# A change to a kernel

A Trainium2 kernel in raw Bass. Each change is traced through the code before it is run; then its result is given, and at the end why.

## The inputs

From the reference program:

~~~python
D_MODEL = 1024
BATCH = 1
SEQ = 1024
DEPTH = 2
POOL_WINDOWS = (2, 4, 8, 16)
N_POOL_GROUPS = 4
POOL_GROUP = D_MODEL // N_POOL_GROUPS
HEAD_DIM = 64
N_HEADS = D_MODEL // HEAD_DIM
N_KV_HEADS = 4
GROUP_SIZE = N_HEADS // N_KV_HEADS
N_BRANCH = 3
CMP_LEN = 32
CMP_STRIDE = 16
CMP_HIDDEN = 4 * HEAD_DIM
SLC_LEN = 64
N_SEL = 4
WINDOW = 256
Q_BLOCK = 128
FORCED_SCORE = 1.0e4
N_BUCKETS = 32
MAX_DISTANCE = 128
D_FF = (7 * D_MODEL) // 2
N_EXPERTS = 8
TOP_K = 2
EPS = 1e-6
NEG = -1e30
TINY = 1e-30
kernel_name = "yoco_pool_nsa_moe_hybrid"
_drawn_inputs = setup_inputs
def setup_inputs(seed: int = 0) -> dict:
    key = jax.random.key(seed)
    ks = iter(jax.random.split(key, 32))
    f32 = jnp.float32
    def nrm(shape, fan_in):
        return jax.random.normal(next(ks), shape, f32) * (fan_in ** -0.5)
    def gain(shape):
        return 1.0 + 0.05 * jax.random.normal(next(ks), shape, f32)
    n_a = DEPTH // 2
    n_b = DEPTH - n_a
    n_dense = (DEPTH + 1) // 2
    n_moe = DEPTH // 2
    HD = N_HEADS * HEAD_DIM
    return {
        "x": jax.random.normal(next(ks), (BATCH, SEQ, D_MODEL), f32),
        "rel_bias": 0.5 * jax.random.normal(next(ks), (N_BUCKETS, N_HEADS), f32),
        "norm_mix": gain((DEPTH, D_MODEL)),
        "norm_ffn": gain((DEPTH, D_MODEL)),
        "pool_w": nrm((n_a, N_POOL_GROUPS, POOL_GROUP, POOL_GROUP), POOL_GROUP),
        "pool_scale": gain((n_a, D_MODEL)),
        "norm_kv": gain((D_MODEL,)),
        "w_kv": nrm((D_MODEL, 2 * N_BRANCH * N_KV_HEADS * HEAD_DIM), D_MODEL),
        "g_k": gain((N_BRANCH, HEAD_DIM)),
        "cmp_pos": 0.1 * jax.random.normal(next(ks), (2, CMP_LEN, HEAD_DIM), f32),
        "cmp_w1": nrm((2, CMP_LEN * HEAD_DIM, CMP_HIDDEN), CMP_LEN * HEAD_DIM),
        "cmp_w2": nrm((2, CMP_HIDDEN, HEAD_DIM), CMP_HIDDEN),
        "w_qg": nrm((n_b, D_MODEL, HD + N_BRANCH * N_HEADS), D_MODEL),
        "g_q": gain((n_b, HEAD_DIM)),
        "w_o": nrm((n_b, HD, D_MODEL), HD),
        "ffn_wg": nrm((n_dense, D_MODEL, D_FF), D_MODEL),
        "ffn_wu": nrm((n_dense, D_MODEL, D_FF), D_MODEL),
        "ffn_wd": nrm((n_dense, D_FF, D_MODEL), D_FF),
        "router": nrm((n_moe, D_MODEL, N_EXPERTS), D_MODEL),
        "moe_wg": nrm((n_moe, N_EXPERTS, D_MODEL, D_FF), D_MODEL),
        "moe_wu": nrm((n_moe, N_EXPERTS, D_MODEL, D_FF), D_MODEL),
        "moe_wd": nrm((n_moe, N_EXPERTS, D_FF, D_MODEL), D_FF),
    }
def setup_inputs(seed=0):
    import zlib
    import numpy as np
    out = dict(_drawn_inputs(seed))
    spreads = {}
    factors = {'norm_kv': 2.702, 'g_k': 4.384, 'g_q': 4.023}
    for name, (base, spread) in spreads.items():
        noise = np.random.default_rng([zlib.crc32(name.encode()), seed]).standard_normal(out[name].shape)
        drawn = base * np.exp(spread * noise) if base else spread * noise
        out[name] = __import__('jax').numpy.asarray(drawn.astype(out[name].dtype))
    for name, factor in factors.items():
        out[name] = (out[name] * factor).astype(out[name].dtype)
    return out
~~~

## The kernel

This version passes the check below. Parts that the changes do not touch are left out, as marked.

~~~python
import concourse.bass as bass
from concourse import mybir
from contextlib import ExitStack, contextmanager
F32, F32R, I32, U32 = mybir.dt.float32, mybir.dt.float32r, mybir.dt.int32, mybir.dt.uint32
ALU, ACT, AX = mybir.AluOpType, mybir.ActivationFunctionType, mybir.AxisListType
SEQ, TILES, EPS = 1024, 8, 1e-6
N_GRP, GRP = 4, 256
N_EXP = 8
N_HEADS, N_KV, DH = 16, 4, 64
N_BUCKETS = 32
NEG, LOWEST = -1e30, -3.0e38
NEAR, CB = 384, 120
VEC = NEAR + 16 * 128
MAX_JOBS, JOB_COUNT_AT, WIDTH_ENDS_AT, WIDTH_COUNTS_AT = 13, 56, 56, 62
JOB_WIDTHS, LONGEST, RECORD_WORDS = (128, 224, 256, 320, 352, 384), 3, 68
# ... lines 16 to 21 left out
def phase_semaphores(nc):
    taken = []
    def new(name):
        taken.append(nc.alloc_semaphore(name))
# ... lines 26 to 29 left out
P = 128
D = 1024
KT = D // P
FF = 3584
MT = FF // P
GROUP = 2
# ... lines 36 to 38 left out
SEGMENTS = 7
def swiglu_jobs(nc, name, wgu, wd, jobs, n_jobs, gather, put, stores, last_base, ident, widths, row_weights):
    CAP = -(-max(widths) // P)
    with ExitStack() as ctx:
        new_semaphore = ctx.enter_context(phase_semaphores(nc))
        def sb(n, shape, dt=F32):
            return ctx.enter_context(nc.sbuf_tensor(f"{name}_{n}", shape, dt))
        def sem(n):
            return new_semaphore(f"{name}_{n}")
        stage, gu_raw = sb("stage", [P, CAP, D]), [sb(f"gu_raw{r}", [P, 2 * D]) for r in range(4)]
        s_gu_loaded = [sem(f"gu_loaded{r}") for r in range(4)]
# ... lines 50 to 55 left out
        wd_raw = [sb(f"wd_raw{s}", [P, GROUP, D]) for s in range(2)]
# ... lines 57 to 59 left out
        hid = [sb(f"hid{s}", [P, CAP * P]) for s in range(2)]
# ... lines 61 to 67 left out
        s_wd_loaded = [sem(f"wd_loaded{s}") for s in range(2)]
# ... lines 69 to 97 left out
        def each_width(eng, body):
            for c in reversed(range(len(widths))):
# ... lines 100 to 102 left out
                with eng.Else():
                    end = eng.value_load(jobs[0:1, WIDTH_ENDS_AT + c:WIDTH_ENDS_AT + c + 1], min_val=0, max_val=MAX_JOBS)
                    first = 0
                    if c + 1 < len(widths):
                        first = eng.value_load(jobs[0:1, WIDTH_ENDS_AT + c + 1:WIDTH_ENDS_AT + c + 2], min_val=0, max_val=MAX_JOBS)
# ... lines 108 to 111 left out
        def _(sp):
# ... lines 113 to 119 left out
            def load_down(ws, j, q, b):
                sp.wait_ge(s_wd_lo, j * NG + q + 1)
                src = wd[bass.ds((ws * NG + q) * GROUP * P, GROUP * P), :]
                sp.dma_start(wd_raw[b][:, :, :], src.rearrange("(a p) d -> p a d", p=P)).then_inc(s_wd_loaded[b], 16)
            first = source(0)
# ... lines 125 to 173 left out
        def _(act):
# ... lines 175 to 186 left out
            def one_job(j, W):
                def job(W):
# ... lines 189 to 215 left out
                    def turned(m, q, s, b):
# ... lines 217 to 237 left out
        def _(dve):
# ... lines 239 to 255 left out
            def one_job(j, W):
                def job(W):
                    tiles = -(-W // P)
                    unit = 12 // tiles
                    def product(N, s):
                        dve.wait_ge(s_silu, N + 1)
                        dve.wait_ge(s_gu, N + 3)
                        dve.tensor_tensor(hid[s][:, 0:W], act_gate[s][:, 0:W],
                                          gate_ps[s][:, W:2 * W] if W == P else up_ps[s][:, 0:W], ALU.mult).then_inc(s_hid, 1)
# ... lines 265 to 316 left out
        def _(pe):
# ... lines 318 to 328 left out
            def one_job(j, W):
                def job(W):
                    tiles = -(-W // P)
                    unit = 12 // tiles
                    def gate_up(n, s):
                        N = j * MT + n
# ... lines 335 to 358 left out
                    def turn_hidden(n, s):
                        N = j * MT + n
# ... lines 361 to 407 left out
        self.eng, self.sem, self.base, self.n = eng, sem, base, 0
# ... lines 409 to 412 left out
def row_rstd(pool, chain, rstd, sums, width, minus_half):
    chain.step(pool.tensor_scalar(rstd, sums, 1.0 / width, EPS, ALU.mult, ALU.add))
# ... lines 415 to 422 left out
    tile(TILES - 1, 1)
def begun(i, n):
# ... lines 425 to 431 stand in the diff
        new_semaphore = ctx.enter_context(phase_semaphores(nc))
        def sb(n, shape, dt=F32):
            return ctx.enter_context(nc.sbuf_tensor(f"pool_{n}", shape, dt))
        def sem(n):
            return new_semaphore(f"pool_{n}")
# ... lines 437 to 448 left out
        d_ps = [ctx.enter_context(nc.psum_tensor(f"pool_d{s}", [P, KT, P], F32)) for s in range(2)]
        y_ps = [ctx.enter_context(nc.psum_tensor(f"pool_y{s}", [P, D], F32)) for s in range(2)]
        s_x = [sem(f"x{i}") for i in range(TILES)]
        s_band, s_g_mix, s_w, s_g_scale, s_g_ffn = (sem(n) for n in ("band", "g_mix", "w", "g_scale", "g_ffn"))
# ... lines 453 to 459 stand in the diff
        spans = [(a, min(a + 512, VEC)) for a in range(0, VEC, 512)]
        vec_ps = [d_ps[n // 2][:, 4 * (n % 2):4 * (n % 2) + 4, :].rearrange("p c n -> p (c n)") for n in range(4)] + [y_ps[0][:, 0:512]]
# ... lines 462 to 464 left out
        def _(sp):
            sp.dma_start(xt[0][:, :], rows(x, 0)).then_inc(s_x[0], 16)
            sp.dma_start(g_mix[:, :], broadcast_rows(gain_mix, D)).then_inc(s_g_mix, 16)
            sp.dma_start(band[:, :, :, :], bands).then_inc(s_band, 16)
            sp.dma_start(xt[1][:, :], rows(x, 1)).then_inc(s_x[1], 16)
            sp.dma_start(w[:, :, :, :], pool_w.rearrange("g (k p) d -> p g k d", p=P)).then_inc(s_w, 16)
            sp.dma_start(xt[2][:, :], rows(x, 2)).then_inc(s_x[2], 16)
            sp.dma_start(g_scale[:, :], broadcast_rows(pool_scale, D)).then_inc(s_g_scale, 16)
            sp.dma_start(g_ffn[:, :], broadcast_rows(gain_ffn, D)).then_inc(s_g_ffn, 16)
# ... lines 474 to 540 left out
        def _(dve):
# ... lines 542 to 547 left out
                dve.scalar_tensor_tensor(out=xh[i % 4][:, :], in0=xt[i][:, :], scalar=rs_x[:, i:i + 1], in1=g_mix[:, :],
                                         op0=ALU.mult, op1=ALU.mult).then_inc(s_xh, 1)
            def normed_mid(i):
# ... lines 551 to 556 stand in the diff
            dve.wait_ge(s_g_ffn, 16)
            for i in range(TILES):
                if i + 2 < TILES:
# ... lines 560 to 565 left out
                if i >= 3:
                    dve.wait_ge(s_hf, i - 2)
                    dve.wait_ge(s_mid_out[i % 3], 16 * (i // 3))
                Chain(dve, s_scaled, i).step(dve.tensor_tensor(mid[i % 3][:, :], y_ps[i % 2][:, :], g_scale[:, :], ALU.mult))
# ... lines 570 to 576 stand in the diff
                pe.wait_ge(s_xh, i + 1)
                if i >= 2:
                    pe.wait_ge(s_diff, i - 1)
# ... lines 580 to 602 left out
                mix(i)
            pe.wait_ge(s_table, 32)
            pe.wait_ge(s_neg, 1)
# ... lines 606 to 617 stand in the diff
    CHUNKS = 7 * SEGMENTS
    with ExitStack() as ctx:
        new_semaphore = ctx.enter_context(phase_semaphores(nc))
        def sb(stack, n, shape, dt=F32):
# ... lines 622 to 652 stand in the diff
        s_hid_out = [sem(f"hid_out{s}") for s in range(2)]
        s_raw = [sem(f"raw{r}") for r in range(4)]
        s_hi, s_lo, s_chunk, s_bank, s_taken, s_y = (sem(n) for n in ("hi_done", "lo_done", "chunk", "bank", "taken", "y_made"))
        block = ctx.enter_context(nc.Block())
        def weights(n, p):
            if p in SUM_NO:
                return w_sum[p][:, :]
# ... lines 660 to 669 stand in the diff
            return {p: ps[3 * (j % 2) + b] for b, of in enumerate(((1, 2), (6, 7, 4), (5, 3))) for p in of}
        def down_banks(n):
            return [ps[b] for b in ((0, 1, 2, 6), (3, 4, 5, 7))[n % 2]]
        def pair_stored(eng, q):
            eng.wait_ge(s_hid_out[q % 2], 48 * (q // 2 + 1))
        hid_rows = hid_parts.rearrange("(a c p) (h n) -> c h p a n", a=7, c=SEGMENTS, n=W)
        wd_rows = wd_parts.rearrange("(a c p) (h n) -> c h p a n", a=4, c=SEGMENTS, n=W)
        @block.sync
        def _(sp):
            def load_gate_up(n):
                for p in (1, 2, 4):
                    sp.wait_ge(s_wlo[p], n - 1)
                sp.wait_ge(s_sum, 4 * (n - 1))
                sp.dma_start(gu_raw[n % 2], wgu[n * P:(n + 1) * P, :]).then_inc(s_gu_loaded[n % 2], 16)
            def load_down(q):
                if q:
                    sp.wait_ge(s_wd_sum, 4 * q)
                else:
                    sp.wait_ge(s_turned, 28)
                sp.dma_start(wd_raw, wd[2 * q * P:(2 * q + 2) * P, :].rearrange("(a p) (h n) -> p a h n", p=P, n=W)).then_inc(s_wd_loaded, 16)
            def store_down_sums(q):
                sp.wait_ge(s_wd_sum, 4 * q + 4)
                sp.dma_start(wd_rows[q // 2, q % 2], wd_sum).then_inc(s_wd_out, 16)
# ... lines 693 to 699 left out
            def load_chunk(x):
# ... lines 701 to 713 left out
                sp.dma_start(a_raw[r][:, :, :], hid_parts[(a * SEGMENTS + c) * P:(a * SEGMENTS + c + 1) * P, :]
                             .rearrange("p (h n) -> p h n", n=W)).then_inc(s_raw[r], 16)
                if p <= 3:
                    odd, half = {1: (0, 0), 2: (1, 0), 3: (1, 1)}[p]
                    of = wd[4 * c * P:4 * (c + 1) * P, half * W:(half + 1) * W].rearrange("(h e p) n -> e p h n", h=2, e=2)[odd]
                else:
                    sp.wait_ge(s_wd_out, 16 * PAIRS)
                    t = (5, 6, 7, 4).index(p)
                    of = wd_parts[(t * SEGMENTS + c) * P:(t * SEGMENTS + c + 1) * P, :].rearrange("p (h n) -> p h n", n=W)
                sp.dma_start(b_raw[r][:, :, :], of).then_inc(s_raw[r], 16)
            load_down(0)
            for j in range(MT):
                if j + 2 < MT:
                    load_gate_up(j + 2)
                if j % 2 == 0 and j:
                    store_hidden(j // 2 - 1)
                if j % 2:
                    store_down_sums(j // 2)
                    if j // 2 + 1 < PAIRS:
                        load_down(j // 2 + 1)
            for x in range(4):
                load_chunk(x)
            store_hidden(PAIRS - 1)
            for x in range(4, CHUNKS):
                load_chunk(x)
            sp.wait_ge(s_y_first, 16 * TILES)
# ... lines 740 to 782 stand in the diff
                    pool.dma_start(y[(first + t) * P:(first + t + 1) * P, half * W:(half + 1) * W], of[:, t, :]).then_inc(done, 16)
            store_y(0, y_11, 0, 0, s_y_first)
            store_y(1, y_22, 4, 1, s_y_last)
            store_y(2, y_12, 0, 1, s_y_first)
            store_y(3, y_sum, 4, 0, s_y_last)
        @block.scalar
        def _(act):
            def rows_hi(kind):
                for u, p, i in units()[4 * kind:4 * kind + 4]:
                    act.wait_ge(s_turned, u + 1)
                    act.copy(h_hi[p][:, :, i * P:(i + 1) * P], turn_bank(u)).then_inc(s_h_hi, 1)
            def weights_hi(n, p):
                if n:
                    act.wait_ge(s_done[p], n)
                if p in SUM_NO:
                    act.wait_ge(s_sum, 4 * n + SUM_NO[p])
                else:
                    act.wait_ge(s_gu_loaded[n % 2], 16 * (n // 2 + 1))
                act.copy(w_hi[p][:, :, :].rearrange("p k n -> p (k n)"), weights(n, p)).then_inc(s_whi[p], 1)
            def take_p1(j):
                act.wait_ge(s_done[1], j + 1)
                if j:
                    act.wait_ge(s_hid_1, j)
                act.copy(up_1[:, :], banks(j)[1][:, :]).then_inc(s_r1, 1)
            def first_gate(j):
                act.wait_ge(s_done[2], j + 1)
                if j:
                    act.wait_ge(s_hid_1, j)
                act.activation(act_1[:, :], banks(j)[1][:, :], ACT.Silu).then_inc(s_act_1, 1)
            def last_gate(j):
                act.wait_ge(s_gate_2, j + 1)
                act.activation(gate_2[:, :], gate_2[:, :], ACT.Silu).then_inc(s_act_2, 1)
            def chunk_hi(x):
                z, r = x % 3, x % 4
                act.wait_ge(s_raw[r], 32 * (x // 4 + 1))
                if x < 3:
                    act.wait_ge(s_done[(5, 7, 2)[z]], MT)
# ... lines 820 to 824 left out
                        act.wait_ge(s_chunk, (SEGMENTS - 1) * n + c + 1)
                act.copy(a_hi[z][:, :, :], a_raw[r][:, :, :]).then_inc(s_hi, 1)
# ... lines 827 to 845 stand in the diff
                    take_p1(j)
                if more:
                    weights_hi(j + 1, 1)
                    weights_hi(j + 1, 6)
                    weights_hi(j + 1, 5)
                    weights_hi(j + 1, 7)
                else:
                    chunk_hi(0)
                first_gate(j)
                if more:
                    weights_hi(j + 1, 2)
                    weights_hi(j + 1, 4)
                else:
                    chunk_hi(1)
                last_gate(j)
                if more:
                    weights_hi(j + 1, 3)
            for x in range(2, CHUNKS):
                chunk_hi(x)
        @block.vector
        def _(dve):
            def rows_lo(kind):
                for u, p, i in units()[4 * kind:4 * kind + 4]:
                    dve.wait_ge(s_h_hi, u + 1)
                    part = (slice(None), slice(None), slice(i * P, (i + 1) * P))
                    dve.tensor_tensor(h_lo[p][part], turn_bank(u), h_hi[p][part], ALU.subtract).then_inc(s_h_lo, 1)
            def weights_lo(n, p):
                dve.wait_ge(s_whi[p], n + 1)
                dve.tensor_tensor(w_lo[p][:, :, :].rearrange("p k n -> p (k n)"), weights(n, p),
                                  w_hi[p][:, :, :].rearrange("p k n -> p (k n)"), ALU.subtract).then_inc(s_wlo[p], 1)
            def sums(n, which):
                a11, a12, a21, a22 = (gu_raw[n % 2][:, at * W:(at + 1) * W] for at in range(4))
                if 1 in which:
                    dve.wait_ge(s_gu_loaded[n % 2], 16 * (n // 2 + 1))
                    dve.tensor_tensor(w_sum[5][:, :], a21, a22, ALU.add).then_inc(s_sum, 1)
                    dve.wait_ge(s_sum, 4 * n + 1)
                    dve.tensor_tensor(w_sum[6][:, :], w_sum[5][:, :], a11, ALU.subtract).then_inc(s_sum, 1)
                if 3 in which:
                    dve.tensor_tensor(w_sum[7][:, :], a11, a21, ALU.subtract).then_inc(s_sum, 1)
                    dve.wait_ge(s_sum, 4 * n + 2)
                    dve.tensor_tensor(w_sum[3][:, :], a12, w_sum[6][:, :], ALU.subtract).then_inc(s_sum, 1)
            def take_p6(j):
                if j:
                    dve.wait_ge(s_hid_2, j)
                dve.wait_ge(s_r1, j + 1)
                dve.wait_ge(s_done[6], j + 1)
                dve.tensor_tensor(gate_2[:, :], banks(j)[6][:, :], up_1[:, :], ALU.add).then_inc(s_u2, 1)
# ... lines 893 to 895 left out
            def take_p5(j):
                dve.wait_ge(s_done[5], j + 1)
                dve.wait_ge(s_u3, j + 1)
                dve.tensor_tensor(up_2[:, :], banks(j)[5][:, :], up_2[:, :], ALU.add).then_inc(s_up_2, 1)
            def take_p4(j):
                dve.wait_ge(s_done[4], j + 1)
                dve.tensor_tensor(up_1[:, :], banks(j)[4][:, :], up_1[:, :], ALU.add).then_inc(s_up_1, 1)
            def take_p3(j):
                dve.wait_ge(s_done[3], j + 1)
                dve.tensor_tensor(gate_2[:, :], banks(j)[3][:, :], gate_2[:, :], ALU.add).then_inc(s_gate_2, 1)
            def first_hidden(j):
                dve.wait_ge(s_act_1, j + 1)
                dve.wait_ge(s_up_1, j + 1)
                if j % 2 == 0 and j:
                    dve.wait_ge(s_hid_sum, 2 * j)
                    pair_stored(dve, j // 2 - 1)
                dve.tensor_tensor(hid[:, j % 2, 0, :], act_1[:, :], up_1[:, :], ALU.mult).then_inc(s_hid_1, 1)
            def last_hidden(j):
# ... lines 914 to 919 stand in the diff
                dve.tensor_tensor(a_lo[z][:, :, :], a_raw[r][:, :, :], a_hi[z][:, :, :], ALU.subtract)
                dve.wait_ge(s_hi, 2 * x + 2)
                dve.tensor_tensor(b_lo[z][:, :, :], b_raw[r][:, :, :], b_hi[z][:, :, :], ALU.subtract).then_inc(s_lo, 1)
            def take_sums(n):
                if n == 0:
                    pair_stored(dve, PAIRS - 2)
                    pair_stored(dve, PAIRS - 1)
                    dve.wait_ge(s_wd_out, 16 * PAIRS)
                for t in range(4):
# ... lines 929 to 936 left out
                    elif DOWN[n] == 6:
                        dve.tensor_tensor(y_sum[:, t, :], out, y_sum[:, t, :], ALU.add).then_inc(s_taken, 1)
                    elif DOWN[n] == 5:
                        dve.tensor_tensor(y_12[:, t, :], out, y_sum[:, t, :], ALU.add).then_inc(s_taken, 1)
                    elif DOWN[n] == 7:
                        dve.tensor_tensor(y_22[:, t, :], out, y_12[:, t, :], ALU.add).then_inc(s_y, 1)
                        dve.tensor_tensor(y_sum[:, t, :], out, y_sum[:, t, :], ALU.add).then_inc(s_taken, 1)
                    elif DOWN[n] == 3:
                        dve.tensor_tensor(y_12[:, t, :], out, y_12[:, t, :], ALU.add).then_inc(s_taken, 1)
                        dve.wait_ge(s_taken, 4 * n + t + 1)
                        dve.sem_inc(s_y, 1)
                    else:
# ... lines 949 to 969 stand in the diff
                    sums(j + 1, (1,))
                    weights_lo(j + 1, 1)
# ... lines 972 to 987 stand in the diff
                    weights_lo(j + 1, 4)
# ... lines 989 to 997 stand in the diff
                if c == 2 and n:
                    take_sums(n - 1)
            take_sums(6)
        @block.tensor
        def _(pe):
            def turn(kind):
# ... lines 1004 to 1018 stand in the diff
                    pe.wait_ge({1: s_act_1, 6: s_up_1, 5: s_gate_2}[p], j - 1)
                if not opens:
                    pe.wait_ge({2: s_r1, 7: s_u2, 4: s_u3, 3: s_up_2}[p], j + 1)
                for k in range(HK):
                    pe.matmul(bank[:, :], w_hi[p][:, k, :], h_hi[p][:, k, :], start=(opens and k == 0), stop=False, skip_group_check=True)
                    pe.matmul(bank[:, :], w_hi[p][:, k, :], h_lo[p][:, k, :], start=False, stop=False, skip_group_check=True)
                    last = pe.matmul(bank[:, :], w_lo[p][:, k, :], h_hi[p][:, k, :], start=False, stop=(k == HK - 1), skip_group_check=True)
                last.then_inc(s_done[p], 1)
            def down(x):
# ... lines 1028 to 1030 left out
                if c == 0 and n < 2:
                    for taken in (s_act_1, s_up_1, s_gate_2):
                        pe.wait_ge(taken, MT - 1 + n)
                elif c == 0:
                    pe.wait_ge(s_taken, 4 * (n - 1))
                last_chunk = c == SEGMENTS - 1
                for t, a in [(t, a) for t in range(4) for a in range(2)] if last_chunk else [(t, a) for a in range(2) for t in range(4)]:
                    out, rows = down_banks(n)[t][:, :], slice(t * P, (t + 1) * P)
                    stop = last_chunk and a == 1
                    pe.matmul(out, a_hi[z][:, a, rows], b_hi[z][:, a, :], start=(c == 0 and a == 0), stop=False)
                    pe.matmul(out, a_hi[z][:, a, rows], b_lo[z][:, a, :], start=False, stop=False)
                    last = pe.matmul(out, a_lo[z][:, a, rows], b_hi[z][:, a, :], start=False, stop=stop)
                    if stop:
                        last.then_inc(s_bank, 1)
# ... lines 1045 to 1063 stand in the diff
def project_heads(nc, x_mid, y_ffn, w_kvq, w_gate, chunk_gains, k_gain, ident, x1, qkv, kt_dram, qt_dram, gates, raw, w_lo1,
                  side_loads, late_loads, first_sum, s_x_first, s_raw_first, s_y_last):
    C, NC = 512, 5
    HK = KT // 2
    NG3 = 3 * N_HEADS
    STEPS, HEAD_STEPS = NC * TILES, range(TILES, NC * TILES)
    with ExitStack() as ctx:
        new_semaphore = ctx.enter_context(phase_semaphores(nc))
        def sb(n, shape, dt=F32):
            return ctx.enter_context(nc.sbuf_tensor(f"kvq_{n}", shape, dt))
        def sem(n):
            return new_semaphore(f"kvq_{n}")
        work = [first_sum[:, 0:D], sb("work1", [P, D])[:, :], first_sum[:, D:2 * D], sb("work3", [P, D])[:, :]]
        xt_hi, xt_lo = sb("xt_hi", [P, KT, SEQ], F32R), sb("xt_lo", [P, KT, SEQ], F32R)
        w_hi = [sb(f"hi{s}", [P, KT, C], F32R) for s in range(2)]
        w_lo = [sb("lo0", [P, KT, C], F32R), w_lo1]
        at, bt = work[0:2], work[2:4]
# ... lines 1081 to 1092 left out
        t_ps = [ctx.enter_context(nc.psum_tensor(f"kvq_t{s}", [P, KT, P], F32)) for s in range(2)]
        s_gain, s_kg, s_gate_w, s_half, s_seen, s_side = (sem(n) for n in ("gain", "kg", "gate_w", "half", "seen", "side"))
# ... lines 1095 to 1097 left out
        s_whi, s_wlo, s_mm, s_free, s_out_made = (sem(n) for n in ("whi", "wlo", "mm", "free", "out_made"))
        s_ot = [sem(f"ot{s}") for s in range(2)]
        s_hsq, s_hsum, s_hrs, s_scaled, s_norm, s_hhi, s_hlo, s_htr, s_tout_made = (
            sem(n) for n in ("head_sq", "head_sum", "head_rs", "scaled", "norm", "head_hi", "head_lo", "head_tr", "tout_made"))
        s_tout = [sem(f"tout{s}") for s in range(2)]
        s_pool, s_late = sem("pool"), sem("late")
# ... lines 1104 to 1295 left out
        def _(dve):
# ... lines 1297 to 1328 left out
            def scale_heads(n):
# ... lines 1330 to 1332 left out
                last = dve.tensor_tensor(nrm_heads(s, heads), acc[n % 4][:, 0:heads * DH].rearrange("p (h d) -> p h d", d=DH),
# ... lines 1334 to 1470 left out
def compress_keys(nc, zrow, first_w1, pos, w1, w2, kc_gain, ident, kct, vc, gates, load_q):
    NBL = 64
    with ExitStack() as ctx:
        new_semaphore = ctx.enter_context(phase_semaphores(nc))
        def sb(n, shape, dt=F32):
            return ctx.enter_context(nc.sbuf_tensor(f"cmp_{n}", shape, dt))
        def sem(n):
            return new_semaphore(f"cmp_{n}")
# ... lines 1479 to 1495 left out
        s_const, s_half, s_zero = sem("const"), sem("half"), sem("zero")
        s_tr, s_zt, s_blk, s_h, s_hid, s_o, s_fin = (sem(n) for n in ("tr", "zt", "blk", "h", "hid", "o", "fin"))
        s_chain, s_pool, s_ss, s_rs, s_norm, s_st, s_ktr = (
            sem(n) for n in ("chain", "pool", "ss", "rs", "norm", "st", "ktr"))
# ... lines 1500 to 1502 left out
        turned = [t_ps[g // 2][:, (g % 2) * NBL:(g % 2 + 1) * NBL] for g in range(N_KV)]
# ... lines 1504 to 1628 left out
    first, last = (P * min(n, parts - 4) // (parts - 4) for n in (part, part + 1))
# ... lines 1630 to 1643 left out
        def sb(n, shape, dt=F32):
            return ctx.enter_context(nc.sbuf_tensor(f"att_{n}", shape, dt))
        def sem(n):
            return new_semaphore(f"att_{n}")
# ... lines 1648 to 1656 left out
        far_min, neg_max, sums, scale = sb("far_min", [P, 8]), sb("neg_max", [P, 8]), sb("sums", [P, 8]), sb("scale", [P, 8])
# ... lines 1658 to 1674 left out
        s_chain = sem("chain")
# ... lines 1676 to 2044 left out
def project_out(nc, ot_rows, w_o, x1, gain, router_gain, router, ident, x2_rows, h_rows, consts, before, token_ids, jobs, slot_ids, slot_to,
                slot_weights, shared, s_wo_first, s_ot_out):
    C, HK = 512, KT // 2
    E3 = LONGEST * N_EXP
    NR, NW = MAX_JOBS + 1, len(JOB_WIDTHS)
    with ExitStack() as ctx:
        new_semaphore = ctx.enter_context(phase_semaphores(nc))
        def sb(n, shape, dt=F32):
            return ctx.enter_context(nc.sbuf_tensor(f"out_{n}", shape, dt))
        def sem(n):
            return new_semaphore(f"out_{n}")
        w_raw = [shared[:, :].rearrange("p (k n) -> p k n", k=HK)] + [sb(f"w_raw{n}", [P, HK, C]) for n in range(1, 4)]
        w_hi, w_lo = sb("w_hi", [P, 2, KT, C], F32R), sb("w_lo", [P, 2, KT, C], F32R)
# ... lines 2058 to 2078 left out
        left, above = sb("left", [P, N_EXP, LONGEST]), sb("above", [P, NW, E3])
        level, height, code, key, order = (sb(n, [P, E3]) for n in ("level", "height", "code", "key", "order"))
        square, at = sb("square", [P, E3, E3]), sb("at", [P, NR, E3])
# ... lines 2082 to 2084 left out
        t_ps = ctx.enter_context(nc.psum_tensor("out_t", [P, KT, P], F32))
        small = ctx.enter_context(nc.psum_tensor("out_small", [P, 3, N_EXP], F32))
        id_ps = ctx.enter_context(nc.psum_tensor("out_id", [P, 3, SLOT_TILES], F32))
# ... lines 2088 to 2090 left out
        s_g, s_r, s_half, s_seen, s_chain, s_rstd = (sem(n) for n in ("g", "r", "half", "seen", "chain", "rstd"))
        s_whi, s_wlo, s_othi, s_otlo, s_mm, s_x2, s_sq, s_rs, s_h, s_t, s_xT, s_l = (
# ... lines 2093 to 2174 left out
        def _(act):
            def weights_hi(n):
                c, half = divmod(n, 2)
                act.wait_ge(s_w[n], 16)
                act.copy(w_hi[:, c, half * HK:(half + 1) * HK, :], w_raw[n][:, :, :]).then_inc(s_whi, 1)
            def rows_hi(i):
                act.wait_ge(s_ot[i % 2], 16 * (i // 2 + 1))
                if i >= 2:
                    act.wait_ge(s_mm, 2 * (i - 1))
                act.copy(ot_hi[i % 2][:, :, :], ot[i % 2][:, :, :]).then_inc(s_othi, 1)
            def turned(i):
# ... lines 2186 to 2214 left out
        def _(dve):
            chain = Chain(dve, s_chain, 0)
            def weights_lo(n):
                c, half = divmod(n, 2)
                part = (slice(None), c, slice(half * HK, (half + 1) * HK))
                dve.wait_ge(s_whi, n + 1)
                dve.tensor_tensor(w_lo[part], w_raw[n][:, :, :], w_hi[part], ALU.subtract).then_inc(s_wlo, 1)
            def rows_lo(i):
                dve.wait_ge(s_othi, i + 1)
                dve.tensor_tensor(ot_lo[i % 2][:, :, :], ot[i % 2][:, :, :], ot_hi[i % 2][:, :, :], ALU.subtract).then_inc(s_otlo, 1)
# ... lines 2225 to 2314 left out
            chain.step(dve.scalar_tensor_tensor(out=key[:, :], in0=level[:, :], scalar=float(E3), in1=const("index"),
                                                op0=ALU.mult, op1=ALU.subtract))
# ... lines 2317 to 2329 left out
            to, of = decoded(0)
            chain.step(dve.tensor_scalar(to, of, 12, None, ALU.logical_shift_right))
            to, of = decoded(1)
            chain.step(dve.tensor_scalar(to, of, 4, 63, ALU.logical_shift_right, ALU.bitwise_and))
            to, of = decoded(2)
# ... lines 2335 to 2348 left out
        def _(pe):
            def multiply(i, c, ks):
# ... lines 2351 to 2356 left out
                for k in ks:
# ... lines 2358 to 2361 left out
                    product = pe.matmul(out, ot_lo[s][:, k, :], w_hi[:, c, k, :], start=False, stop=(k == KT - 1))
                if ks[-1] == KT - 1:
                    product.then_inc(s_mm, 1)
            def turn(i, half):
                pe.wait_ge(s_x2, 2 * i + half + 1)
                if i:
                    pe.wait_ge(s_xT, 2 * (i - 1) + half + 1)
                for k in range(half * HK, (half + 1) * HK):
                    turned = pe.transpose(t_ps[:, k, :], x2[i % 3][:, k * P:(k + 1) * P], ident)
                turned.then_inc(s_t, 1)
# ... lines 2372 to 2389 left out
            def slot_tokens(i):
                pe.wait_ge(s_hot, 8 * (i + 1))
                for choice in range(2):
                    product = pe.matmul(id_ps[:, :, :], in_tile[:, i % 2, choice, :], tile_ids[:, i % 2, choice, :, :],
# ... lines 2394 to 2419 left out
def trunk(nc, x, onehot, rel_bias, gain_mix0, gain_ffn0, gain_ffn1, pool_w, pool_scale, chunk_gains, w_kvq, w_gate, k_gains,
          cmp_pos, cmp_w1, cmp_w2, w_o, ffn_wgu, ffn_wd, router_gain, router, moe_wgu, moe_wd, bands, identity, win_mask,
          sel_const, row_valid, route_const, before, token_ids, out):
    def dram(name, shape, dt=F32):
        return nc.dram_tensor(name, shape, dt, kind="Internal").ap()
    x_mid, y_ffn, x1 = (dram(n, [SEQ, D]) for n in ("x_mid", "y_ffn", "x1"))
    hid_parts, wd_parts = dram("hid_parts", [7 * SEGMENTS * P, D]), dram("wd_parts", [4 * SEGMENTS * P, D])
# ... lines 2427 to 2432 left out
    with ExitStack() as whole:
        def sb(stack, name, shape, dt=F32):
            return stack.enter_context(nc.sbuf_tensor(name, shape, dt))
        ident_t = sb(whole, "ident", [P, P])
        ident = ident_t[:, :]
# ... lines 2438 to 2440 left out
        s_gu_first = [nc.alloc_semaphore(f"gu_first{s}") for s in range(2)]
        s_x_first, s_raw_first, s_wo_first = (nc.alloc_semaphore(n) for n in ("x_first", "raw_first", "wo_first"))
        s_y_first, s_y_last = (nc.alloc_semaphore(n) for n in ("y_first", "y_last"))
# ... lines 2444 to 2458 stand in the diff
            cmpb = sb(att, "cmpb", [P, N_HEADS, CB])
            gates = sb(att, "gates", [P, TILES, 3 * N_HEADS])
# ... lines 2461 to 2468 left out
            with ExitStack() as early:
# ... lines 2470 to 2533 left out
def shape_constants():
# ... lines 2535 to 2548 left out
    bands = np.zeros((P, 3, N_GRP, P), f)
# ... lines 2550 to 2578 left out
def kernel(x, rel_bias, norm_mix, norm_ffn, pool_w, pool_scale, norm_kv, w_kv, g_k, cmp_pos, cmp_w1, cmp_w2, w_qg, g_q,
# ... lines 2580 to 2610 left out
    for name in _INS:
        v = np.ascontiguousarray(arrays[name])
        ins[f"in_{name}"] = v
        args.append(nc.dram_tensor(f"in_{name}", v.shape, mybir.dt.from_np(v.dtype), kind="ExternalInput").ap())
# ... lines 2615 to 2618 left out
~~~

## The check

Each version is built for the chip and then run in the instruction-level simulator with its race detector on. The run must end, and the outputs must be finite and agree with the reference within bounds. A version can fail by a data race, a semaphore race, a deadlock, NaN or inf, wrong values, a read of memory that it has not written, or a refusal by the build. The simulator fills memory that was never written with NaN and refuses most reads of bytes that still belong to an earlier tile.

## Change 1, to the kernel above

~~~diff
--- before.py
+++ after.py
@@ -425,7 +425,7 @@
     return not isinstance(i, int) or i >= n
 def broadcast_rows(vector, n):
     return vector.to_broadcast([P, n])
-def pool_mixer(nc, x, gain_mix, gain_ffn, pool_scale, pool_w, bands, x_mid, h_rows, identity, ident,
+def pool_mixer(nc, x, gain_mix, gain_ffn, pool_scale, pool_w, bands, x_mid, h_rows, h_parts, identity, ident,
                k_gains, k_gain_dram, rel_bias, onehot, vec_dram, ffn_wgu, gu_raw, s_gu_loaded):
     NB1, NK = N_BUCKETS + 1, (2 * N_KV + 1) * DH
     with ExitStack() as ctx:
@@ -453,7 +453,7 @@
         s_small, s_gains, s_table, s_neg, s_product, s_vec_mm, s_vec_made, s_stored = (
             sem(n) for n in ("small", "gains", "table", "neg", "product", "vec_mm", "vec_made", "stored"))
         s_mid_out = [sem(f"mid_out{s}") for s in range(3)]
-        s_half, s_seen, s_pool, s_scaled = (sem(n) for n in ("half", "seen", "chain", "scaled"))
+        s_half, s_seen, s_pool, s_scaled, s_parts = (sem(n) for n in ("half", "seen", "chain", "scaled", "parts"))
         s_sq_x, s_rs_x, s_xh, s_d, s_diff, s_y, s_mid, s_sq_mid, s_rs_mid, s_hf = (
             sem(n) for n in ("sq_x", "rs_x", "xh", "d", "diff", "y", "mid", "sq_mid", "rs_mid", "hf"))
         block = ctx.enter_context(nc.Block())
@@ -551,6 +551,17 @@
                 dve.wait_ge(s_rs_mid, i + 1)
                 dve.scalar_tensor_tensor(out=h_rows[:, i, :], in0=mid[i % 3][:, :], scalar=rs_mid[:, i:i + 1], in1=g_ffn[:, :],
                                          op0=ALU.mult, op1=ALU.mult).then_inc(s_hf, 1)
+            def row_parts(i):
+                first, second = h_rows[:, i, 0:D // 2], h_rows[:, i, D // 2:D]
+                late_first, late_second = h_rows[:, i + 4, 0:D // 2], h_rows[:, i + 4, D // 2:D]
+                t1, t2, t3, t4 = (h_parts[p][:, i, :] for p in (5, 6, 7, 4))
+                dve.wait_ge(s_hf, i + 5)
+                dve.tensor_tensor(t1, late_first, first, ALU.subtract).then_inc(s_parts, 1)
+                dve.tensor_tensor(t3, late_second, late_first, ALU.subtract).then_inc(s_parts, 1)
+                dve.wait_ge(s_parts, 4 * i + 1)
+                dve.tensor_tensor(t2, late_second, t1, ALU.subtract).then_inc(s_parts, 1)
+                dve.wait_ge(s_parts, 4 * i + 3)
+                dve.tensor_tensor(t4, second, t2, ALU.subtract).then_inc(s_parts, 1)
             normed_x(0)
             normed_x(1)
             dve.wait_ge(s_g_scale, 16)
@@ -570,7 +581,10 @@
                 dve.tensor_tensor(mid[i % 3][:, :], mid[i % 3][:, :], xt[i][:, :], ALU.add).then_inc(s_mid, 1)
                 if i:
                     normed_mid(i - 1)
+                if i >= 5:
+                    row_parts(i - 5)
             normed_mid(TILES - 1)
+            row_parts(3)
         @block.tensor
         def _(pe):
             def smooth(i):
@@ -606,12 +620,11 @@
             pe.wait_ge(s_mid, TILES - 1)
             for n, (a, b) in enumerate(spans):
                 pe.matmul(vec_ps[n][0:N_HEADS, 0:b - a], tab[:, :], hot[:, a:b], start=True, stop=True).then_inc(s_vec_mm, 1)
-def dense_ffn(nc, h_rows, gu_raw, s_gu_loaded, wgu, wd, hid_parts, wd_parts, y, ident, next_loads, s_y_first, s_y_last):
+def dense_ffn(nc, h_rows, h_parts, gu_raw, s_gu_loaded, wgu, wd, hid_parts, wd_parts, y, ident, next_loads, s_y_first, s_y_last):
     W = 512
     HK = KT // 2
     PAIRS = MT // 2
-    FIRST, REST = (1, 5, 6, 2, 7, 4, 3), (1, 6, 5, 7, 2, 4, 3)
-    TURNED = (1, 3, 2, 5, 7, 6, 4)
+    ORDER = (1, 6, 5, 7, 2, 4, 3)
     SUM_NO = {5: 1, 6: 2, 7: 3, 3: 4}
     DOWN = (1, 2, 6, 5, 7, 3, 4)
     HID_PART = {1: 0, 2: 1, 4: 2, 5: 3, 6: 4, 7: 5, 3: 6}
@@ -622,31 +635,34 @@
             return stack.enter_context(nc.sbuf_tensor(f"ffn_{n}", shape, dt))
         def sem(n):
             return new_semaphore(f"ffn_{n}")
-        w_hi = {p: sb(ctx, f"w_hi{p}", [P, HK, P], F32R) for p in REST}
-        w_lo = {p: sb(ctx, f"w_lo{p}", [P, HK, P], F32R) for p in REST}
-        w_sum = {p: sb(ctx, f"w_sum{p}", [P, W]) for p in SUM_NO}
-        act_1, up_1, gate_2, up_2 = (sb(ctx, n, [P, W]) for n in ("act_1", "up_1", "gate_2", "up_2"))
         with ExitStack() as above:
             h_hi, h_lo = {}, {}
-            for p in REST:
-                h_hi[p], h_lo[p] = sb(above, f"h_hi{p}", [P, HK, W], F32R), sb(above, f"h_lo{p}", [P, HK, W], F32R)
+            for n in ("hi2", "hi4", "hi3", "lo3", "hi1", "lo1", "hi6", "lo6", "hi5", "lo5", "hi7", "lo7", "lo2", "lo4"):
+                (h_hi if n[:2] == "hi" else h_lo)[int(n[2])] = sb(above, f"h_{n}", [P, HK, W], F32R)
+        a_hi, a_lo, b_hi, b_lo = {}, {}, {}, {}
+        a_hi[2], a_lo[2] = (sb(ctx, f"{n}2", [P, 2, W], F32R) for n in ("a_hi", "a_lo"))
+        sb(ctx, "between", [P, 3 * HK, W])
         a_raw, b_raw = [], []
         for r in range(4):
             a_raw.append(sb(ctx, f"a_raw{r}", [P, 2, W]))
             b_raw.append(sb(ctx, f"b_raw{r}", [P, 2, W]))
-        a_hi, a_lo, b_hi, b_lo = [], [], [], []
-        for z in range(3):
-            for n, of in (("a_hi", a_hi), ("a_lo", a_lo), ("b_hi", b_hi), ("b_lo", b_lo)):
-                of.append(sb(ctx, f"{n}{z}", [P, 2, W], F32R))
+        for z in range(2):
+            a_hi[z], a_lo[z], b_hi[z], b_lo[z] = (sb(ctx, f"{n}{z}", [P, 2, W], F32R) for n in ("a_hi", "a_lo", "b_hi", "b_lo"))
+        b_hi[2], b_lo[2] = (sb(ctx, f"{n}2", [P, 2, W], F32R) for n in ("b_hi", "b_lo"))
+        sb(ctx, "behind", [P, HK, W])
+        w_hi = {p: sb(ctx, f"w_hi{p}", [P, HK, P], F32R) for p in ORDER}
+        w_lo = {p: sb(ctx, f"w_lo{p}", [P, HK, P], F32R) for p in ORDER}
+        w_sum = {p: sb(ctx, f"w_sum{p}", [P, W]) for p in SUM_NO}
+        act_1, up_1, gate_2, up_2 = (sb(ctx, n, [P, W]) for n in ("act_1", "up_1", "gate_2", "up_2"))
         quarter = [h_rows[:, 2 * n:2 * n + 2, :] for n in range(4)]
         hid = quarter[0].rearrange("p a (h n) -> p a h n", n=W)
         hid_sum, wd_sum = (quarter[n].rearrange("p a (h n) -> p (a h) n", n=W) for n in (1, 3))
         wd_raw = quarter[2].rearrange("p a (h n) -> p a h n", n=W)
         y_sum, y_12, y_11, y_22 = (q.rearrange("p a (h n) -> p (a h) n", n=W) for q in quarter)
         ps = [ctx.enter_context(nc.psum_tensor(f"ffn_ps{b}", [P, W], F32)) for b in range(8)]
-        s_turned, s_made, s_h_hi, s_h_lo = (sem(n) for n in ("turned", "made", "h_hi_done", "h_lo_done"))
+        s_turned, s_h_hi, s_h_lo = (sem(n) for n in ("turned", "h_hi_done", "h_lo_done"))
         s_sum = sem("sum")
-        s_whi, s_wlo, s_done = ({p: sem(f"{n}{p}") for p in REST} for n in ("w_hi_done", "w_lo_done", "product"))
+        s_whi, s_wlo, s_done = ({p: sem(f"{n}{p}") for p in ORDER} for n in ("w_hi_done", "w_lo_done", "product"))
         s_r1, s_u2, s_u3, s_up_1, s_up_2, s_gate_2 = (sem(n) for n in ("r1", "u2", "u3", "up_1", "up_2", "gate_2"))
         s_act_1, s_act_2, s_hid_1, s_hid_2 = (sem(n) for n in ("act_1", "act_2", "hid_1", "hid_2"))
         s_hid_sum, s_wd_sum, s_wd_loaded, s_wd_out = (sem(n) for n in ("hid_sum", "wd_sum", "wd_loaded", "wd_out"))
@@ -660,10 +676,12 @@
             at = {1: 0, 2: 1, 4: 3}[p]
             return gu_raw[n % 2][:, at * W:(at + 1) * W]
         def row_part(p, i):
-            tile, at = {1: (0, 0), 3: (4, W), 2: (0, W), 5: (0, 0), 7: (4, 0), 6: (4, W), 4: (0, W)}[p]
+            if p in h_parts:
+                return h_parts[p][:, i, :]
+            tile, at = {1: (0, 0), 2: (0, W), 3: (4, W)}[p]
             return h_rows[:, tile + i, at:at + W]
         def units():
-            return [(u, TURNED[u // 4], u % 4) for u in range(28)]
+            return [(u, ORDER[u // 4], u % 4) for u in range(28)]
         def turn_bank(u):
             return ps[4 + u % 4][:, :].rearrange("p (k n) -> p k n", n=P)
         def banks(j):
@@ -740,43 +758,6 @@
             next_loads(sp)
         @block.gpsimd
         def _(pool):
-            def combine(out, a, b, op, done):
-                pool.tensor_tensor(out, a, b, op).then_inc(done, 1)
-            for n, (p, a, b, turned) in enumerate(((5, 7, 1, 0), (7, 3, 7, None), (6, 3, 5, 1), (4, 2, 6, 2))):
-                for i in range(4):
-                    if turned is not None:
-                        pool.wait_ge(s_turned, 4 * turned + i + 1)
-                    if n:
-                        pool.wait_ge(s_made, 4 * n)
-                    combine(row_part(p, i), row_part(a, i), row_part(b, i), ALU.subtract, s_made)
-            def down_sums(q):
-                pool.wait_ge(s_wd_loaded, 16 * (q + 1))
-                if q:
-                    pool.wait_ge(s_wd_out, 16 * q)
-                b11, b12, b21, b22 = (wd_raw[:, a, h, :] for a in range(2) for h in range(2))
-                t1, t2, t3, t4 = (wd_sum[:, t, :] for t in range(4))
-                combine(t1, b12, b11, ALU.subtract, s_wd_sum)
-                pool.wait_ge(s_wd_sum, 4 * q + 1)
-                combine(t2, b22, t1, ALU.subtract, s_wd_sum)
-                combine(t3, b22, b12, ALU.subtract, s_wd_sum)
-                pool.wait_ge(s_wd_sum, 4 * q + 2)
-                combine(t4, b21, t2, ALU.subtract, s_wd_sum)
-            def hidden_sums(q):
-                pool.wait_ge(s_hid_1, 2 * q + 2)
-                pool.wait_ge(s_hid_2, 2 * q + 2)
-                if q:
-                    pair_stored(pool, q - 1)
-                a11, a21, a12, a22 = (hid[:, a, h, :] for a in range(2) for h in range(2))
-                s1, s2, s3, s4 = (hid_sum[:, t, :] for t in range(4))
-                combine(s1, a21, a22, ALU.add, s_hid_sum)
-                pool.wait_ge(s_hid_sum, 4 * q + 1)
-                combine(s2, s1, a11, ALU.subtract, s_hid_sum)
-                combine(s3, a11, a21, ALU.subtract, s_hid_sum)
-                pool.wait_ge(s_hid_sum, 4 * q + 2)
-                combine(s4, a12, s2, ALU.subtract, s_hid_sum)
-            for q in range(PAIRS):
-                down_sums(q)
-                hidden_sums(q)
             def store_y(n, of, first, half, done):
                 for t in range(4):
                     pool.wait_ge(s_y, 4 * n + t + 1)
@@ -827,19 +808,11 @@
                 act.copy(b_hi[z][:, :, :], b_raw[r][:, :, :]).then_inc(s_hi, 1)
             rows_hi(0)
             weights_hi(0, 1)
-            rows_hi(1)
-            rows_hi(2)
-            weights_hi(0, 5)
-            rows_hi(3)
-            take_p1(0)
-            weights_hi(0, 6)
-            rows_hi(4)
-            rows_hi(5)
-            weights_hi(0, 2)
-            weights_hi(0, 7)
-            weights_hi(0, 4)
-            rows_hi(6)
-            weights_hi(0, 3)
+            for kind in range(1, 7):
+                rows_hi(kind)
+                weights_hi(0, ORDER[kind])
+                if kind == 2:
+                    take_p1(0)
             for j in range(MT):
                 more = j + 1 < MT
                 if j:
@@ -914,6 +887,32 @@
                 dve.wait_ge(s_act_2, j + 1)
                 dve.wait_ge(s_up_2, j + 1)
                 dve.tensor_tensor(hid[:, j % 2, 1, :], gate_2[:, :], up_2[:, :], ALU.mult).then_inc(s_hid_2, 1)
+            def down_sum(q, n):
+                dve.wait_ge(s_wd_loaded, 16 * (q + 1))
+                if q:
+                    dve.wait_ge(s_wd_out, 16 * q)
+                if n in (1, 3):
+                    dve.wait_ge(s_wd_sum, 4 * q + (n + 1) // 2)
+                b11, b12, b21, b22 = (wd_raw[:, a, h, :] for a in range(2) for h in range(2))
+                t1, t2, t3, t4 = (wd_sum[:, t, :] for t in range(4))
+                to, of, less = ((t1, b12, b11), (t2, b22, t1), (t3, b22, b12), (t4, b21, t2))[n]
+                dve.tensor_tensor(to, of, less, ALU.subtract).then_inc(s_wd_sum, 1)
+            def hidden_sum(q, n):
+                if n == 0 and q:
+                    pair_stored(dve, q - 1)
+                if n == 0:
+                    dve.wait_ge(s_hid_2, 2 * q + 2)
+                if n in (1, 3):
+                    dve.wait_ge(s_hid_sum, 4 * q + (n + 1) // 2)
+                a11, a21, a12, a22 = (hid[:, a, h, :] for a in range(2) for h in range(2))
+                s1, s2, s3, s4 = (hid_sum[:, t, :] for t in range(4))
+                to, a, b = ((s1, a21, a22), (s2, s1, a11), (s3, a11, a21), (s4, a12, s2))[n]
+                dve.tensor_tensor(to, a, b, ALU.add if n == 0 else ALU.subtract).then_inc(s_hid_sum, 1)
+            def side_sum(j, n):
+                if j % 2:
+                    down_sum(j // 2, n)
+                elif j:
+                    hidden_sum(j // 2 - 1, n)
             def chunk_lo(x):
                 z, r = x % 3, x % 4
                 dve.wait_ge(s_hi, 2 * x + 1)
@@ -949,21 +948,12 @@
                         dve.tensor_tensor(y_sum[:, t, :], out, y_sum[:, t, :], ALU.add).then_inc(s_y, 1)
             rows_lo(0)
             weights_lo(0, 1)
-            rows_lo(1)
-            sums(0, (1,))
-            rows_lo(2)
-            weights_lo(0, 5)
-            rows_lo(3)
-            sums(0, (3,))
-            weights_lo(0, 6)
-            rows_lo(4)
-            rows_lo(5)
-            weights_lo(0, 2)
-            weights_lo(0, 7)
-            weights_lo(0, 4)
-            take_p6(0)
-            rows_lo(6)
-            weights_lo(0, 3)
+            sums(0, (1, 3))
+            for kind in range(1, 7):
+                rows_lo(kind)
+                weights_lo(0, ORDER[kind])
+                if kind == 3:
+                    take_p6(0)
             for j in range(MT):
                 more = j + 1 < MT
                 if more:
@@ -972,16 +962,20 @@
                 if j:
                     take_p6(j)
                 if more:
+                    sums(j + 1, (3,))
                     weights_lo(j + 1, 6)
-                    sums(j + 1, (3,))
                     weights_lo(j + 1, 5)
+                side_sum(j, 1)
                 take_p7(j)
                 take_p5(j)
                 if more:
                     weights_lo(j + 1, 7)
-                    weights_lo(j + 1, 2)
                 else:
                     chunk_lo(0)
+                side_sum(j, 2)
+                side_sum(j, 3)
+                if more:
+                    weights_lo(j + 1, 2)
                 take_p4(j)
                 first_hidden(j)
                 if more:
@@ -989,9 +983,13 @@
                 else:
                     chunk_lo(1)
                 take_p3(j)
+                if more:
+                    side_sum(j + 1, 0)
                 last_hidden(j)
                 if more:
                     weights_lo(j + 1, 3)
+            for n in range(4):
+                hidden_sum(PAIRS - 1, n)
             for x in range(2, CHUNKS):
                 chunk_lo(x)
                 n, c = divmod(x, SEGMENTS)
@@ -1004,15 +1002,13 @@
                 for u, p, i in units()[4 * kind:4 * kind + 4]:
                     if u >= 4:
                         pe.wait_ge(s_h_lo, u - 3)
-                    if kind >= 3:
-                        pe.wait_ge(s_made, u - 11)
                     for k in range(HK):
                         last = pe.transpose(turn_bank(u)[:, k, :], row_part(p, i)[:, k * P:(k + 1) * P], ident)
                     last.then_inc(s_turned, 1)
             def product(j, p):
                 bank = banks(j)[p]
                 if j == 0:
-                    pe.wait_ge(s_h_lo, 4 * TURNED.index(p) + 4)
+                    pe.wait_ge(s_h_lo, 4 * ORDER.index(p) + 4)
                 pe.wait_ge(s_wlo[p], j + 1)
                 opens = p in (1, 6, 5)
                 if opens and j >= 2:
@@ -1045,19 +1041,12 @@
                 if not last_chunk:
                     last.then_inc(s_chunk, 1)
             turn(0)
-            turn(1)
-            product(0, 1)
-            turn(2)
-            turn(3)
-            product(0, 5)
-            turn(4)
-            turn(5)
-            product(0, 6)
-            turn(6)
-            for p in (2, 7, 4, 3):
-                product(0, p)
+            for kind in range(1, 7):
+                turn(kind)
+                product(0, ORDER[kind - 1])
+            product(0, 3)
             for j in range(1, MT):
-                for p in REST:
+                for p in ORDER:
                     product(j, p)
             for x in range(CHUNKS):
                 down(x)
@@ -2444,15 +2433,18 @@
         gu_raw = [first_sum[:, :], shared[:, :]]
         fore = whole.enter_context(ExitStack())
         h_rows = sb(fore, "h_rows", [P, TILES, D])
-        pool_mixer(nc, x, gain_mix0, gain_ffn0, pool_scale, pool_w, bands, x_mid, h_rows, identity, ident,
+        parts = fore.enter_context(ExitStack())
+        h_parts = {p: sb(parts, f"h_part{p}", [P, TILES // 2, D // 2]) for p in (5, 6, 4, 7)}
+        pool_mixer(nc, x, gain_mix0, gain_ffn0, pool_scale, pool_w, bands, x_mid, h_rows, h_parts, identity, ident,
                    k_gains, k_gain_dram, rel_bias, onehot, bias_vec, ffn_wgu, gu_raw, s_gu_first)
+        parts.close()
         def first_sum_inputs(sp):
             sp.dma_start(first_sum[:, 0:D], x_mid[0:P, :]).then_inc(s_x_first, 16)
             sp.dma_start(first_sum[:, D:2 * D], y_ffn[0:P, :]).then_inc(s_x_first, 16)
             sp.dma_start(shared[:, :], w_kvq[0:P, 0:2 * D]).then_inc(s_raw_first, 16)
         def first_out_weights(sp):
             sp.dma_start(shared[:, :], w_o[0:P, 0:2 * D]).then_inc(s_wo_first, 16)
-        dense_ffn(nc, h_rows, gu_raw, s_gu_first, ffn_wgu, ffn_wd, hid_parts, wd_parts, y_ffn, ident, first_sum_inputs, s_y_first, s_y_last)
+        dense_ffn(nc, h_rows, h_parts, gu_raw, s_gu_first, ffn_wgu, ffn_wd, hid_parts, wd_parts, y_ffn, ident, first_sum_inputs, s_y_first, s_y_last)
         fore.close()
         with ExitStack() as att:
             win = sb(att, "win", [P, N_HEADS, 3 * P])
~~~

### Trace

1. Hunks in order.
   - `pool_mixer` gains `h_parts` and semaphore `s_parts`. DVE gets `row_parts`, called at i = 5, 6, 7 and once after the loop.
   - `dense_ffn` takes `h_parts`. `FIRST`/`REST`/`TURNED` become one `ORDER`.
   - The SBUF layout is reordered, with fillers `between` and `behind`; `s_made` goes.
   - `row_part` reads `h_parts` for 4, 5, 6, 7.
   - The Pool block loses the row differences, `down_sums` and `hidden_sums`.
   - ACT and DVE prologues become loops over kinds.
   - DVE gains `down_sum`, `hidden_sum`, `side_sum`; its main loop places `side_sum` in four spots, plus a tail for the last pair.
   - PE drops the `s_made` wait and interleaves turns and products by kind.
   - `trunk` allocates the parts and closes their stack before `dense_ffn`.

2. `row_parts` arithmetic. The removed code made 5 = 7 − 1, 7 = 3 − 7, 6 = 3 − 5, 4 = 2 − 6, where old slot 7 was `(4, 0)` and slot 3 was `(4, W)`. The new code gives t1 = late_first − first (5), t3 = late_second − late_first (7), t2 = late_second − t1 (6), t4 = second − t2 (4). The destination tuple `(5, 6, 7, 4)` matches t1..t4, so the values are equal.

3. `row_parts` timing. At i = 5 `normed_mid(4)` precedes `row_parts(0)`, which waits `s_hf` for 5; that is the fifth increment. At i = 7, `row_parts(2)` waits for 7, after `normed_mid(6)`. The last, `row_parts(3)`, waits for 8 after `normed_mid(7)`. Inside, t2 reads t1 after `s_parts >= 4i+1`, and t4 reads t2 after `4i+3`, which is t2's own increment (t1, t3, t2). The same-engine read-after-write that the Trainium skill's VectorE page warns about is therefore covered by waits.

4. Does the ffn layout overwrite parts still being read? Each h tensor is 4·512·4 = 8 KiB, like each part. Assuming stack placement from the released base, `hi2` lies on part 5, `hi4` on 6, `hi3` on 4, `lo3` on 7. With `ORDER = (1, 6, 5, 7, 2, 4, 3)`, hi2 is written at kind 4 after part 5 is turned at kind 2. hi4 is written at kind 5, and part 6 was turned at kind 1. hi3 and lo3 are written at kind 6, after kinds 5 and 3. `act.wait_ge(s_turned, u + 1)` orders each, because transposes complete in program order on PE.

5. Is there room? The ffn overlay holds 8 + 24 + 32 + 32 + 8 + 8 = 112 KiB under the 44 KiB of w and row buffers: 156 KiB, the same peak as 44 + 112 before. In `pool_mixer` 32 KiB is added, but its allocations at 437 to 448 are left out, so that total cannot be formed.

6. Startup order of kinds.
   - PE: turn(0), turn(1), product(0,1), turn(2), product(0,6), turn(3), product(0,5), turn(4), product(0,7), turn(5), product(0,2), turn(6), product(0,4), product(0,3).
   - product(0,7) needs `s_u2 >= 1`, from `take_p6(0)` at DVE kind 3. That needs `s_r1`, from ACT's `take_p1(0)` at kind 2, and done[6]; both are reachable.
   - product(0,4) needs `s_u3` from `take_p7(0)` in DVE's trip j = 0. DVE first passes `rows_lo(6)`, whose turn(6) PE has issued before product(0,4). No cycle.
   - product(0,3) waits `s_h_lo` for 28, so turn banks 4..7 are free before trip 1 uses them.

7. Reuse of h_rows. `hid` occupies tiles 0 and 1, first written by `first_hidden(0)`. It follows `take_p4(0)` and done[4], hence turn(6). `load_down(0)` waits `s_turned` for 28. Both are ordered after the transposes.

8. DVE trip j = 0. `sums(1, (1,))` and `weights_lo(1, 1)` proceed; `side_sum(0, n)` does nothing, since j % 2 is 0 and j is 0. `take_p7(0)` raises `s_u3`, then take_p5, take_p4, first_hidden and take_p3 follow. Then `side_sum(1, 0)` calls `down_sum(0, 0)`, waiting `s_wd_loaded` for 16, which SP's first `load_down` meets. `last_hidden(0)` takes `s_hid_2` from 0 to 1.

9. DVE trip j = 1. `side_sum(1, 1)` waits `s_wd_sum` for 1 (met by t1). n = 2 has no chain wait, and n = 3 waits for 2, t2's increment. `first_hidden(1)` and `take_p3(1)` follow. The next lines are:
   `if more: side_sum(j + 1, 0)` and then `last_hidden(j)`.
   With j + 1 = 2, `side_sum` takes `elif j: hidden_sum(j // 2 - 1, n)`, that is `hidden_sum(0, 0)`.

10. What does `hidden_sum(0, 0)` wait for? q = 0 skips `pair_stored`. The next statement is `dve.wait_ge(s_hid_2, 2 * q + 2)`, a wait for 2. The printed increment is in `last_hidden`: `ALU.mult).then_inc(s_hid_2, 1)`. Only `last_hidden(0)` has run, so the value is 1. The second increment belongs to `last_hidden(1)`, the next call on this same DVE stream, behind the wait.

11. Could another engine supply it? The removed Pool code only waited on `s_hid_2`, and a separate engine could do that while DVE continued. Printed ACT and PE code never increments it. The remaining body of take_p7, at 893 to 895, is left out; an increment there would contradict `take_p6`'s `dve.wait_ge(s_hid_2, j)` as a per-trip count. VectorE's queue is strict FIFO, and the wait sits ahead of the product in the stream, so nothing passes it.

12. Is the data dependency real as well? `s1 = a21 + a22`, where a22 is `hid[:, 1, 1, :]`, written by `last_hidden(1)`. The wait is therefore meaningful, and it stands on the wrong side of its producer. For odd j the count needed is always j + 1 while only j are available; the first meeting is j = 1.

13. The other engines then stop: DVE never gives `weights_lo(2, 3)`, PE stalls in trip 2, and SP stalls in `store_hidden(0)`. The tail, `for n in range(4): hidden_sum(PAIRS - 1, n)`, is placed after the final `last_hidden` and would have been sound, but is never reached.

14. Weighing: the self-wait in trip 1 is certain on every schedule. The only earlier competitor is SBUF space in `pool_mixer`, which the printed lines cannot decide. The row differences, overlay and startup order all close. The forecast is a hang in `dense_ffn`, with DVE waiting for `s_hid_2` to reach 2 while it holds 1.

Verdict before the run: it deadlocks (chance of passing: 2 in 100).

### Result

The version deadlocked.

~~~text
DeadlockException: Deadlock detected!
simulate(): machine quiescent with 31 timeline(s) still parked — deadlock:
  core 0 I-1088: parked on SemWait { wait: SyncWait { sync_type: semaphore, id: 159, ant_name: Some("ffn_y_made"), wait_mode: sem_ge_imm, wait_value: Some(1), wait_reg: None }, receive_overhead_ns: 8 }
  core 0 I-1255: parked on SemWait { wait: SyncWait { sync_type: semaphore, id: 112, ant_name: Some("ffn_sum"), wait_mode: sem_ge_imm, wait_value: Some(14), wait_reg: None }, receive_overhead_ns: 8 }
  core 0 I-2340: parked on SemWait { wait: SyncWait { sync_type: semaphore, id: 143, ant_name: Some("ffn_hid_2"), wait_mode: sem_ge_imm, wait_value: Some(2), wait_reg: None }, receive_overhead_ns: 7 }
  core 0 I-4336: parked on SemWait { wait: SyncWait { sync_type: semaphore, id: 135, ant_name: Some("ffn_u2"), wait_mode: sem_ge_imm, wait_value: Some(3), wait_reg: None }, receive_overhead_ns: 29 }
[cut]
~~~

## Trying a fix

Step 10 found it: I-2340 is parked on `ffn_hid_2` for 2, `hidden_sum(0, 0)` ahead of `last_hidden(1)`. The printed part shows the rest stalled behind. The same kind of misplacement recurs in trip 27: `chunk_lo(0)` precedes `side_sum(27, 3)`, which `store_down_sums(13)` needs before `load_chunk(0)`.

~~~diff
--- before.py
+++ after.py
@@ -971,10 +971,10 @@
                 if more:
                     weights_lo(j + 1, 7)
-                else:
-                    chunk_lo(0)
                 side_sum(j, 2)
                 side_sum(j, 3)
                 if more:
                     weights_lo(j + 1, 2)
+                else:
+                    chunk_lo(0)
                 take_p4(j)
                 first_hidden(j)
@@ -984,8 +984,7 @@
                     chunk_lo(1)
                 take_p3(j)
+                last_hidden(j)
                 if more:
                     side_sum(j + 1, 0)
-                last_hidden(j)
-                if more:
                     weights_lo(j + 1, 3)
             for n in range(4):
~~~

After `last_hidden(j)`, `s_hid_2` reaches j + 1, exactly what an even j + 1 asks. In trip 27 `s_wd_sum` now reaches 56 before DVE waits for chunk 0, so SP can leave its loop. No tensor or count changes, and `s_hid_sum` still reaches 2j before `first_hidden(j)`. The remaining risk lies in left-out waits of `load_chunk` and `store_hidden`, and in races beyond the first hang; it looks small. Chance of passing: 86 in 100.

The patched version passed the check.

The run confirms that the two moves together pass. No run tested the second alone, and the patched version was not run on a chip. The patch cures the fault and adds no wait. The first side sum now stands behind DVE's wait for `s_act_2`, and `chunk_lo(0)` behind two down sums. Trip 27 might also be mended on SP, by storing after the first four chunk loads. It rests on waits of `load_chunk` that are left out.

## Why change 1 failed

The rule is that a stream cannot pass a wait whose increment comes later in that same stream. It follows from the code and from the Trainium skill's VectorE and ScalarE rule, on its PSUM page, that those queues are strict FIFO. Before the change the hidden sums ran on Pool, which could wait for `s_hid_2` while DVE went on to the product.

The second cycle runs through three engines. A wait may not stand ahead of work that another engine needs before it can cause the awaited increment. DVE's `chunk_lo(0)` needs ACT's `chunk_hi(0)`, and that needs SP's `load_chunk(0)`. SP comes to it only once `s_wd_sum` is 56. Before the change Pool raised that count to 56 without needing anything from DVE's trip 27. No run reached this cycle, so it rests on the printed lines.

A chip would hang too; the skill's debugging page lists unsatisfiable waits as a cause.

The trace in hindsight. The forecast of a hang was right. Step 10 decided it, with steps 9, 11 and 12.

Step 13's "DVE never gives `weights_lo(2, 3)`, PE stalls in trip 2" names the right trip but not the link: PE parks earlier in that trip, at `product(2, 7)`, for want of `take_p6(2)`. Its claim that the tail "would have been sound" holds for the tail's own waits, and the patched version keeps those lines unchanged; but with only the first wait cured, the trip 27 cycle would stop DVE before the tail. The trace never examined SP's `store_down_sums(13)` ahead of `load_chunk(0)`. The patched version leaves SP as it is and moves `chunk_lo(0)` behind the side sums on DVE.

Step 11 set aside left-out lines 893 to 895, and the result settles that doubt. Step 5's `pool_mixer` space stayed open, and the run shows that the build accepted it. Step 4 assumed stack placement.

To carry over. When work moves from a helper engine into the stream that produces its inputs, compare each moved wait's count with the increments issued earlier in that stream, for the first trip that uses it. Then do the same for the last trip, including other engines' loads that wait on the moved work.
